# A change to a kernel

A Trainium2 kernel in Tile for eight cores. Each change is traced through the code before it is run; then its result is given, and at the end why.

## The inputs

From the reference program:

~~~python
D_MODEL = 2048
BATCH = 1
SEQ = 256
DEPTH = 2
CHUNK = 64
N_MIXERS = 2
POOL_WINDOWS = (2, 4, 8, 16)
N_POOL_GROUPS = len(POOL_WINDOWS)
POOL_GROUP_DIM = D_MODEL // N_POOL_GROUPS
HGRN_EXPAND = 128
HGRN_HEADS = D_MODEL // HGRN_EXPAND
HGRN_DK = HGRN_EXPAND
HGRN_DV = D_MODEL // HGRN_HEADS
D_FF = -(-8 * D_MODEL // (3 * 256)) * 256
N_MOD = 6
EPS = 1e-6
kernel_name = 'hybrid_pool_hgrn2_adaln_trunk'
_drawn_inputs = setup_float32
def setup_float32(seed: int = 0) -> dict:
    key = jax.random.key(0)
    ks = jax.random.split(key, 16)
    n_pool = (DEPTH + 1) // 2
    n_hgrn = DEPTH // 2
    D, G = D_MODEL, POOL_GROUP_DIM
    nrm = jax.random.normal
    f32 = jnp.float32
    return {
        'x': nrm(ks[0], (BATCH, SEQ, D), f32),
        'c': nrm(ks[1], (BATCH, D), f32),
        'norm_mix_gain': 1.0 + 0.02 * nrm(ks[2], (DEPTH, D), f32),
        'norm_ffn_gain': 1.0 + 0.02 * nrm(ks[3], (DEPTH, D), f32),
        'w_ada': 0.5 * D ** -0.5 * nrm(ks[4], (DEPTH, D, N_MOD * D), f32),
        'b_ada': 0.02 * nrm(ks[5], (DEPTH, N_MOD * D), f32),
        'pool_w': G ** -0.5 * nrm(ks[6], (n_pool, N_POOL_GROUPS, G, G), f32),
        'pool_scale': 1.0 + 0.02 * nrm(ks[7], (n_pool, D), f32),
        'hgrn_w_in': D ** -0.5 * nrm(ks[8], (n_hgrn, D, 4 * D), f32),
        'hgrn_w_out': D ** -0.5 * nrm(ks[9], (n_hgrn, D, D), f32),
        'hgrn_norm_gain': 1.0 + 0.02 * nrm(ks[10], (n_hgrn, D), f32),
        'hgrn_lb': 1.0 + 0.1 * nrm(ks[11], (DEPTH, D), f32),
        'w_ffn_in': D ** -0.5 * nrm(ks[12], (DEPTH, D, 2 * D_FF), f32),
        'w_ffn_out': D_FF ** -0.5 * nrm(ks[13], (DEPTH, D_FF, D), f32),
        'final_gain': 1.0 + 0.02 * nrm(ks[14], (D,), f32),
    }
def setup_float32(seed=0):
    import zlib
    import numpy as np
    out = dict(_drawn_inputs(seed))
    spreads = {}
    factors = {'norm_mix_gain': 5.737,
     'norm_ffn_gain': 6.68,
     'pool_scale': 8.0,
     'hgrn_norm_gain': 8.0,
     'hgrn_lb': 3.54,
     'final_gain': 2.781}
    for name, (base, spread) in spreads.items():
        noise = np.random.default_rng([zlib.crc32(name.encode()), seed]).standard_normal(out[name].shape)
        drawn = base * np.exp(spread * noise) if base else spread * noise
        out[name] = __import__('jax').numpy.asarray(drawn.astype(out[name].dtype))
    for name, factor in factors.items():
        out[name] = (out[name] * factor).astype(out[name].dtype)
    return out
def setup_inputs():
    return {k: jnp.asarray(v).astype(jnp.bfloat16) for k, v in setup_float32(0).items()}
~~~

## The kernel

This version passes the check below.

~~~python
import numpy as np
import ml_dtypes
from concourse import mybir, bass
F32 = mybir.dt.float32
BF = mybir.dt.bfloat16
ALU = mybir.AluOpType
ACT = mybir.ActivationFunctionType
AX = mybir.AxisListType
EPS = 1e-6
NL = 8
LEVELS = (64, 32, 16, 8, 4, 2, 1)
def input_shard_spec():
    return {"w_ffn_out": (None, ("core_a", "core_b", "hbm"), None)}
def _bf(a):
    return np.ascontiguousarray(a).astype(ml_dtypes.bfloat16)
def _pool_table():
    pm = np.zeros((4, 256, 256), np.float32)
    for g, w in enumerate((2, 4, 8, 16)):
        for t in range(256):
            n = min(t + 1, w)
            pm[g, t - n + 1 : t + 1, t] = 1.0 / n
            pm[g, t, t] -= 1.0
    return pm.reshape(4, 2, 128, 256).transpose(0, 2, 1, 3)
def _decay_tables():
    m = np.zeros((128, 9, 128), np.float32)
    mask = np.zeros((128, 9, 128), np.float32)
    for l, h in enumerate(LEVELS):
        for t in range(128):
            b0 = (t // (2 * h)) * 2 * h
            mid = b0 + h
            if t >= mid:
                m[mid : t + 1, 1 + l, t] = 1.0
                mask[b0:mid, 1 + l, t] = 1.0
            else:
                m[t + 1 : mid, 1 + l, t] = 1.0
    for t in range(128):
        m[t + 1 :, 0, t] = 1.0
        m[: t + 1, 8, t] = 1.0
        mask[t, 0, t] = mask[t, 8, t] = 1.0
    return m.reshape(128, 9 * 128), mask.reshape(128, 9 * 128)
def kernel(tc, ins, outs):
    import contextlib
    with contextlib.ExitStack() as ctx:
        _kernel(tc, ins, outs, ctx)
def _kernel(tc, ins, outs, ctx):
    nc = tc.nc
    V, S, T = nc.vector, nc.scalar, nc.tensor
    out = outs[0]
    ET = mybir.EngineType
    def bc(ap, n):
        return ap.unsqueeze(1).to_broadcast([ap.shape[0], n, ap.shape[1]])
    m_np, mask_np = _decay_tables()
    c_id = nc.inline_tensor(_bf(np.eye(128)), name="c_id")
    c_idf = nc.inline_tensor(np.eye(128, dtype=np.float32), name="c_idf")
    c_m = nc.inline_tensor(_bf(m_np), name="c_m")
    c_mask = nc.inline_tensor(_bf(mask_np), name="c_mask")
    c_pool = nc.inline_tensor(_bf(_pool_table()), name="c_pool")
    p_s = nc.sync.partition_id()
    p_a = nc.scalar.partition_id()
    grp_s, grp_a = p_s // 2, p_a // 2
    P = ctx.enter_context(tc.sbuf_pool(name="P", bufs=1))
    W = ctx.enter_context(tc.sbuf_pool(name="W", bufs=1))
    AD = ctx.enter_context(tc.sbuf_pool(name="AD", bufs=6))
    T2 = ctx.enter_context(tc.sbuf_pool(name="T2", bufs=2))
    T1 = ctx.enter_context(tc.sbuf_pool(name="T1", bufs=1))
    PS = ctx.enter_context(tc.psum_pool(name="PS", bufs=6))
    PX = ctx.enter_context(tc.psum_pool(name="PX", bufs=2))
    def pt(shape, dt, name):
        return P.tile(shape, dt, name=name)
    def acc(shape, name):
        return PS.tile(shape, F32, name=name, tag="acc")
    def aux(shape, name):
        return PX.tile(shape, F32, name=name, tag="aux")
    rst0 = pt([128, 8, 2], F32, "rst0")
    rsc = pt([128, 8, 2], F32, "rsc")
    rx = [[pt([128, 8, 2, 129 - h], BF, f"rx{e}{h}") for h in range(2)] for e in range(2)]
    rx.append(rx[0])
    rs = [[pt([128, 8, 1], F32, f"rs{e}{h}") for h in range(2)] for e in range(3)]
    ra = [[pt([128, 8, 2, 128], BF, f"ra{h}") for h in range(2)]] * 2
    rf = [pt([128, 8, 258], BF, f"rf{h}") for h in range(2)]
    rab = [ra[1][1][:].rearrange("p r a f -> p (r a f)")[:, 1024 * i : 1024 * i + 1024].rearrange("p (r a f) -> p r a f", r=8, a=1) for i in range(2)]
    flat = [rst0, rsc] + rx[0] + rx[1] + [t for e in rs for t in e] + ra[0] + rf
    cc = ctx.enter_context(tc.collective(replica_groups=[list(range(8))], shared_outs=[t[:] for t in flat], sems=23))
    next_sem = iter(cc.sems)
    ctx.enter_context(tc.manual_schedule(engines={ET.PE, ET.SP, ET.Activation, ET.DVE, ET.Pool}))
    def gather(dst, src):
        pat = "R p f -> S p R f" if len(dst.shape) == 3 else "R p a f -> S p R a f"
        sem = next(next_sem)
        inc = cc.remote_dma_broadcast_einops(dst[:], src[:], remote_sem=sem, repeat=pat)
        cc.wait_inc(sem, inc, acquire=[dst[:]])
    def alltoall(dst, src):
        sem = next(next_sem)
        inc = cc.remote_dma_broadcast_einops(dst[:], src[:], remote_sem=sem, rearrange="R p S a f -> S p R a f")
        cc.wait_inc(sem, inc, acquire=[dst[:]])
    idb = pt([128, 128], BF, "idb")
    idf = pt([128, 128], F32, "idf")
    onesb = pt([128, 128], BF, "onesb")
    onesf = pt([128, 128], F32, "onesf")
    mm = pt([128, 9 * 128], BF, "mm")
    mask = pt([128, 9, 128], BF, "mask")
    pm = pt([128, 2, 256], BF, "pm")
    rows_c = pt([16, 128], BF, "rows_c")
    rows_p = pt([14, 256], BF, "rows_p")
    rows_q = pt([6, 256], BF, "rows_q")
    xo = pt([128, 2, 256], BF, "xo")
    fgr = pt([128, 256], BF, "fgr")
    scr = AD.tile([128, 16, 256], BF, name="scr", tag="ada")
    xg = scr[:, 0:4, :].rearrange("p a f -> p (a f)").rearrange("p (t f) -> p t f", t=2)
    xn = scr[:, 4:8, :].rearrange("p a f -> p (a f)").rearrange("p (t f) -> p t f", t=2)
    wpool = scr[:, 8:12, :]
    dT = scr[:, 12:16, :]
    V.memset(onesb[:], 1.0)
    V.memset(onesf[:], 1.0)
    x = ins["x"]
    SL = S.dma_start
    own_a = bass.ds(p_a * 256, 256)
    SL(out=rows_c[:], in_=ins["c"][0, :].rearrange("(r f) -> r f", f=128))
    SL(out=idb[:], in_=c_id[:, :])
    SL(out=xo[:], in_=x[0, :, own_a].rearrange("(t p) f -> p t f", p=128))
    warmt = pt([128, 1], F32, "warmt")
    S.activation(warmt[:], onesf[:, 0:1], ACT.Silu)
    SL(out=rows_p[0:12, :], in_=ins["b_ada"][:, :].flatten().rearrange("(m f) -> m f", f=2048)[:, own_a])
    SL(out=rows_p[12:14, :], in_=ins["norm_mix_gain"][:, own_a])
    SL(out=pm[:], in_=c_pool[bass.ds(grp_a, 1), :, :, :].rearrange("o p t f -> p (o t) f"))
    ps = aux([128, 16], "psc")
    T.matmul(ps[:], lhsT=rows_c[:], rhs=idb[0:16, 0:16], start=True, stop=True)
    cond = pt([128, 16], BF, "cond")
    S.activation(cond[:], ps[:], ACT.Silu)
    st0 = pt([128, 2], F32, "st0")
    for t in range(2):
        junk = T1.tile([128, 256], BF, name="junk0", tag="junk0")
        S.activation(junk[:], xo[:, t, :], ACT.Square, accum_out=st0[:, t : t + 1])
    gather(rst0, st0)
    SL(out=rows_q[0:1, :], in_=ins["pool_scale"][:, own_a])
    SL(out=rows_q[1:2, :], in_=ins["hgrn_norm_gain"][:, own_a])
    SL(out=rows_q[2:4, :], in_=ins["norm_ffn_gain"][:, own_a])
    SL(out=rows_q[4:6, :], in_=ins["hgrn_lb"][:, own_a])
    SL(out=idf[:], in_=c_idf[:, :])
    DEPTH = 3
    loads = []
    def L(out, in_):
        i = nc.sync.dma_start(out=out, in_=in_)
        i = getattr(i, "ins", i)
        if len(loads) >= DEPTH:
            tc.add_manual_dep(i, loads[-DEPTH].name,
                              mybir.DependencyInfo(mybir.DependencyClass.Sync, mybir.DependencyReason.DATA), reason="bound the queue")
        loads.append(i)
    def load_sq(src, name):
        t = AD.tile([128, 16, 256], BF, name=name, tag="ada")
        for a, b in ((0, 5), (5, 10), (10, 16)):
            L(t[:, a:b, :], src[128 * a : 128 * b].rearrange("(k p) f -> p k f", p=128))
        return t
    def load_ada(l, n):
        return load_sq(ins["w_ada"][l, :, bass.ds(p_s * 256 + n * 2048, 256)], f"ada{l}{n}")
    def load_wi(l, q):
        t = W.tile([128, 2, 1408], BF, name=f"wi{l}_{q}", tag=f"wi{q}")
        src = ins["w_ffn_in"][l, q * 256 : (q + 1) * 256, :]
        def cols(c0, n):
            return src[:, bass.ds(p_s * 704 + c0, n)].rearrange("(k p) f -> p k f", p=128)
        L(t[:, :, 0:704], cols(0, 704))
        nc.sync.dma_start(out=t[:, :, 704:768], in_=cols(5632 + 640, 64))
        L(t[:, :, 768:1408], cols(5632, 640))
        return t
    wot = []
    def load_wo(l):
        wot.append(W.tile([128, 2048], BF, name=f"wot{l}", tag="wot"))
        wo = []
        for q in range(4):
            t = W.tile([128, 5, 512], BF, name=f"wo{l}_{q}", tag=f"wo{q}")
            src = ins["w_ffn_out"][l, :, q * 512 : (q + 1) * 512]
            L(t[:, 0:3, :], src[0:384, :].rearrange("(k p) f -> p k f", p=128))
            L(t[:, 3:5, :], src[384:640, :].rearrange("(k p) f -> p k f", p=128))
            if q == 0:
                L(wot[l][0:64, :], ins["w_ffn_out"][l, 640:704, :])
            wo.append(t)
        return wo
    def load_h(j):
        return load_sq(ins["hgrn_w_in"][0, :, bass.ds(p_s * 256 + 2048 * j, 256)], f"whin{j}")
    ada = {}
    L(xg, x[0, :, bass.ds(grp_s * 512, 512)].rearrange("(t p) f -> p t f", p=128))
    ada[1] = load_ada(0, 1)
    ada[2] = load_ada(0, 2)
    L(wpool, ins["pool_w"][0, bass.ds(grp_s, 1), :, bass.ds((p_s % 2) * 256, 256)].rearrange("o (k p) f -> p (o k) f", p=128))
    ada[4] = load_ada(0, 4)
    ada[3] = load_ada(0, 3)
    wi0 = [load_wi(0, q) for q in range(8)]
    wo0 = load_wo(0)
    ada[5] = load_ada(0, 5)
    ada[7] = load_ada(1, 1)
    ada[6] = load_ada(1, 0)
    whin = {1: load_h(1), 0: load_h(0)}
    L(mm[:], c_m[:, :])
    whin[2] = load_h(2)
    L(mask[:], c_mask[:, :].rearrange("p (l f) -> p l f", l=9))
    whin[3] = load_h(3)
    ada[8] = load_ada(1, 2)
    ada[10] = load_ada(1, 4)
    whout = load_sq(ins["hgrn_w_out"][0, :, bass.ds(p_s * 256, 256)], "whout")
    ada[9] = load_ada(1, 3)
    wi1 = [load_wi(1, q) for q in range(8)]
    wo1 = load_wo(1)
    ada[11] = load_ada(1, 5)
    L(fgr[:], ins["final_gain"][bass.ds(p_s * 256, 256)].partition_broadcast(128))
    modt = pt([128, 12, 2], F32, "modt")
    par = pt([128, 20, 2], F32, "par")
    def matvec(n):
        ps = aux([128, 2], f"mv{n}")
        for j in range(2):
            for k in range(16):
                T.matmul(ps[:, j : j + 1], lhsT=ada[n][:, k, j * 128 : (j + 1) * 128], rhs=cond[:, k : k + 1],
                         start=(k == 0), stop=(k == 15))
        V.tensor_add(modt[:, n, :], ps[:], par[:, n, :])
    I32 = mybir.dt.int32
    def rstd(o, i, n, w=1, E=V):
        hf = T2.tile([128, 2], F32, name="nh", tag="nh")
        a = T2.tile([128, 2], F32, name="na", tag="na")
        hf, a = hf[:, 0:w], a[:, 0:w]
        E.tensor_scalar(hf, i, 0.5 / n, 0.5 * EPS, op0=ALU.mult, op1=ALU.add)
        E.tensor_scalar(o.bitcast(I32), hf.bitcast(I32), -0.5, 0x5F3759DF - (1 << 22), op0=ALU.mult, op1=ALU.add)
        if E is V:
            for _ in range(2):
                for i in range(w):
                    c = slice(i, i + 1)
                    E.scalar_tensor_tensor(a[:, c], o[:, c], hf[:, c], o[:, c], op0=ALU.mult, op1=ALU.mult)
                for i in range(w):
                    c = slice(i, i + 1)
                    E.scalar_tensor_tensor(o[:, c], a[:, c], 1.5, o[:, c], op0=ALU.subtract, op1=ALU.mult)
            return
        for _ in range(2):
            E.tensor_tensor(a, o, o, op=ALU.mult)
            E.tensor_tensor(a, a, hf, op=ALU.mult)
            E.tensor_scalar(a, a, 1.5, None, op0=ALU.subtract)
            E.tensor_tensor(o, a, o, op=ALU.mult)
    def warm(n):
        ps = aux([128, 128], "warm")
        for i in range(n):
            T.matmul(ps[:], lhsT=onesb[:], rhs=onesb[:], start=True, stop=True)
    ps = aux([128, 2, 14], "psp")
    for s_ in range(2):
        T.matmul(ps[:, s_, :], lhsT=rows_p[:, s_ * 128 : (s_ + 1) * 128], rhs=idb[0:14, 0:14], start=True, stop=True)
    V.tensor_copy(par[:, 0:14, :].rearrange("p r s -> p s r"), ps[:])
    xT = [pt([128, 2, 256], F32, f"xT{i}") for i in range(2)] * 2
    for ct in range(2):
        ps = acc([128, 256], "psxo")
        for t in range(2):
            T.matmul(ps[:, t * 128 : (t + 1) * 128], lhsT=xo[:, t, ct * 128 : (ct + 1) * 128], rhs=idb[:], start=True, stop=True)
        V.tensor_copy(xT[0][:, ct, :], ps[:])
    matvec(1)
    s0o = pt([128, 2], F32, "s0o")
    V.scalar_tensor_tensor(s0o[:], modt[:, 1, :], 1.0, par[:, 12, :], op0=ALU.add, op1=ALU.mult)
    gather(rsc, s0o)
    ss0 = pt([128, 2], F32, "ss0")
    r0 = pt([128, 2], F32, "r0")
    V.tensor_reduce(ss0[:], rst0[:].rearrange("p r t -> p t r"), axis=AX.X, op=ALU.add)
    rstd(r0[:], ss0[:], 2048.0, 2)
    for t in range(2):
        V.tensor_scalar(xn[:, t, :], xg[:, t, :], r0[:, t : t + 1], None, op0=ALU.mult)
    warm(20)
    psd = []
    for ct in range(4):
        ps = acc([128, 256], "psd")
        for t in range(2):
            T.matmul(ps[:], lhsT=xn[:, t, ct * 128 : (ct + 1) * 128], rhs=pm[:, t, :], start=(t == 0), stop=(t == 1))
        psd.append(ps)
    s0 = pt([128, 2, 2], F32, "s0")
    S.copy(s0[:], rsc[:, bass.ds(grp_a * 2, 2), :])
    for ct in range(4):
        V.tensor_scalar(dT[:, ct, :], psd[ct][:], s0[:, ct // 2, ct % 2 : ct % 2 + 1], None, op0=ALU.mult)
    ps = aux([128, 2, 6], "psq")
    for s_ in range(2):
        T.matmul(ps[:, s_, :], lhsT=rows_q[:, s_ * 128 : (s_ + 1) * 128], rhs=idb[0:6, 0:6], start=True, stop=True)
    V.tensor_copy(par[:, 14:20, :].rearrange("p r s -> p s r"), ps[:])
    matvec(2)
    g0 = pt([128, 2], F32, "g0")
    V.tensor_mul(g0[:], modt[:, 2, :], par[:, 14, :])
    for ot in range(2):
        ps = acc([128, 256], "psy")
        for ct in range(4):
            T.matmul(ps[:], lhsT=wpool[:, ct, ot * 128 : (ot + 1) * 128], rhs=dT[:, ct, :], start=(ct == 0), stop=(ct == 3))
        V.scalar_tensor_tensor(xT[1][:, ot, :], ps[:], g0[:, ot : ot + 1], xT[0][:, ot, :], op0=ALU.mult, op1=ALU.add)
    def scale_of(n, gain):
        s_ = pt([128, 2], F32, f"scale{n}")
        V.scalar_tensor_tensor(s_[:], modt[:, n, :], 1.0, par[:, gain, :], op0=ALU.add, op1=ALU.mult)
        return s_
    def send_x(e, xt, s_, shn, h):
        sl = slice(h * 128, h * 128 + 128)
        pay = T1.tile([128, 2, 129 - h], BF, name=f"pay{e}{h}", tag=f"pay{h}")
        for ct in range(2):
            V.tensor_scalar(pay[:, ct, 0:128], xt[:, ct, sl], s_[:, ct : ct + 1], None, op0=ALU.mult)
        if h == 0:
            V.tensor_copy(pay[:, :, 128], modt[:, shn, :])
        gather(rx[e][h], pay)
        sq = T1.tile([128, 2, 128], BF, name="sq", tag=f"sq{h}")
        S.activation(sq[:], xt[:, :, sl], ACT.Square)
        def stats():
            ps = aux([128, 1], "psst")
            for ct in range(2):
                T.matmul(ps[:], lhsT=sq[:, ct, :], rhs=onesb[:, 0:1], start=(ct == 0), stop=(ct == 1))
            stt = T1.tile([128, 1], F32, name=f"stt{e}{h}", tag=f"stt{h}")
            V.tensor_copy(stt[:], ps[:])
            gather(rs[e][h], stt)
        return stats
    def rstat(e, h):
        r = pt([128, 1], F32, f"r{e}{h}")
        sr = pt([128, 1], F32, f"sr{e}{h}")
        E = V if (e, h) in ((0, 0), (0, 1), (1, 0), (2, 1)) else nc.gpsimd
        rv = rs[e][h][:].rearrange("p r o -> p (r o)")
        if E is V:
            V.tensor_reduce(sr[:], rv, axis=AX.X, op=ALU.add)
        else:
            t4 = T2.tile([128, 4], F32, name="t4", tag="t4")
            E.tensor_tensor(t4[:], rv[:, 0:4], rv[:, 4:8], op=ALU.add)
            E.tensor_tensor(t4[:, 0:2], t4[:, 0:2], t4[:, 2:4], op=ALU.add)
            E.tensor_tensor(sr[:], t4[:, 0:1], t4[:, 1:2], op=ALU.add)
        rstd(r[:], sr[:], 2048.0, 1, E)
        dg = T1.tile([128, 128], F32, name="dg", tag=f"dg{h}")
        E.tensor_scalar(dg[:], idf[:], r[:], None, op0=ALU.mult)
        return dg
    def rbcast(dg, h):
        ps = aux([128, 128], "psR")
        T.matmul(ps[:], lhsT=onesf[:], rhs=dg[:], start=True, stop=True)
        R = T1.tile([128, 128], F32, name=f"R{h}", tag=f"R{h}")
        S.copy(R[:], ps[:])
        return R
    class Ffn:
        def __init__(self, l, e, wi, wo):
            self.l, self.e, self.wi, self.wo = l, e, wi, wo
            self.bias = pt([128, 6, 2], F32, f"bias{l}")
            self.u, self.R, self.ps, self.snd = {}, {}, {}, {}
            self.late = None
        def start(self, h):
            if h == 0:
                nc.gpsimd.memset(wot[self.l][64:128, :].bitcast(F32), 0.0)
            self.u[h] = T2.tile([128, 6, 128], BF, name=f"u{self.l}{h}", tag="et")
            V.memset(self.u[h][64:128, 5, :], 0.0)
        def bank(self, h, j):
            n = 129 - h
            self.ps[h, j] = acc([128, 2, n] if j < 5 else [128, n], f"psf{h}")
        def mms(self, h, j, k0, k1, first=True):
            ps = self.ps[h, j]
            for k in range(k0, k1):
                rhs = rx[self.e][h][:, k // 2, k % 2, :]
                w = self.wi[k // 2][:, k % 2, :]
                if j < 5:
                    for ab in range(2):
                        T.matmul(ps[:, ab, :], lhsT=w[:, ab * 768 + j * 128 : ab * 768 + j * 128 + 128], rhs=rhs, start=(k == 0 and ab == 0 and first), stop=(k == 15 and ab == 1), skip_group_check=True)
                else:
                    T.matmul(ps[:], lhsT=w[:, 640:768], rhs=rhs, start=(k == 0 and first), stop=(k == 15), skip_group_check=True)
        def evac(self, h, j):
            ps, R, bias, u = self.ps[h, j], self.R[h], self.bias, self.u[h]
            m = 128 if j < 5 else 64
            t = T2.tile([128, 2, 128], F32, name="tf", tag="tf")
            if j < 5:
                if h == 0:
                    V.tensor_copy(bias[:, j, :], ps[:, :, 128])
                V.tensor_tensor(t[:], ps[:, :, 0:128], bc(R[:], 2), op=ALU.mult)
            else:
                for ab in range(2):
                    lo = 64 * ab
                    if h == 0:
                        V.tensor_copy(bias[0:64, 5, ab : ab + 1], ps[lo : lo + 64, 128:129])
                    V.tensor_tensor(t[0:64, ab, :], ps[lo : lo + 64, 0:128], R[lo : lo + 64, :], op=ALU.mult)
            sg = T2.tile([128, 128], F32, name="sg", tag="sg")
            S.activation(sg[0:m], t[0:m, 0, :], ACT.Silu, bias=bias[0:m, j, 0:1])
            self.flush()
            self.late = lambda: V.scalar_tensor_tensor(u[0:m, j, :], t[0:m, 1, :], bias[0:m, j, 1:2], sg[0:m], op0=ALU.add, op1=ALU.mult)
        def flush(self):
            if self.late:
                self.late()
                self.late = None
        def tile(self, h, j):
            self.bank(h, j)
            self.mms(h, j, 0, 16)
        def out(self, h, q, mid=None, act=None):
            self.flush()
            if q == 0:
                self.snd[h] = T1.tile([128, 8, 2, 128], BF, name=f"snd{self.l}{h}", tag="snd")
            ps = acc([128, 4, 128], f"pso{h}")
            u = self.u[h]
            for o in range(4):
                for k in range(4):
                    T.matmul(ps[:, o, :], lhsT=self.wo[q][:, k, o * 128 : (o + 1) * 128], rhs=u[:, k, :], start=(k == 0 and o == 0), stop=False, skip_group_check=True)
            if mid:
                mid()
            for o in range(4):
                c0 = q * 512 + o * 128
                T.matmul(ps[:, o, :], lhsT=self.wo[q][:, 4, o * 128 : (o + 1) * 128], rhs=u[:, 4, :], start=False, stop=False, skip_group_check=True)
                T.matmul(ps[:, o, :], lhsT=wot[self.l][:, c0 : c0 + 128], rhs=u[:, 5, :], start=False, stop=True, skip_group_check=True)
            dst = self.snd[h][:, 2 * q : 2 * q + 2, :, :].rearrange("p a b f -> p (a b) f")
            if act is None:
                act = q % 2 == 1
            if act:
                S.copy(dst, ps[:])
            else:
                V.tensor_copy(dst, ps[:])
            if q == 3:
                alltoall(ra[self.l][h], self.snd[h])
        def out_ct(self, h, ct, r0, r1, act):
            self.flush()
            if ct == 0 and r0 == 0:
                self.snd[h] = T1.tile([128, 2, 8, 1, 128], BF, name=f"snd{self.l}{h}", tag="snd")
            ps = acc([128, r1 - r0, 128], f"pso{h}")
            u = self.u[h]
            for r in range(r0, r1):
                c0 = (2 * r + ct) * 128
                for k in range(5):
                    T.matmul(ps[:, r - r0, :], lhsT=self.wo[c0 // 512][:, k, c0 % 512 : c0 % 512 + 128], rhs=u[:, k, :], start=(k == 0), stop=False)
                T.matmul(ps[:, r - r0, :], lhsT=wot[self.l][:, c0 : c0 + 128], rhs=u[:, 5, :], start=False, stop=True)
            dst = self.snd[h][:, ct, r0:r1, 0, :]
            if act:
                S.copy(dst, ps[:])
            else:
                V.tensor_copy(dst, ps[:])
            if r1 == 8:
                alltoall(rab[ct], self.snd[h][:, ct])
    def ffn_red(h, xi, xo_, g_):
        ps = aux([128, 2, 128], f"psr{h}")
        for s_ in range(8):
            T.matmul(ps[:], lhsT=idb[:], rhs=ra[0][h][:, s_, :, :], start=(s_ == 0), stop=(s_ == 7))
        sl = slice(h * 128, h * 128 + 128)
        for ct in range(2):
            V.scalar_tensor_tensor(xo_[:, ct, sl], ps[:, ct, :], g_[:, ct : ct + 1], xi[:, ct, sl], op0=ALU.mult, op1=ALU.add)
    matvec(4)
    sf0 = scale_of(4, 16)
    matvec(3)
    stats = [send_x(0, xT[1], sf0, 3, h) for h in range(2)]
    for s_ in stats:
        s_()
    warm(20)
    f0 = Ffn(0, 0, wi0, wo0)
    dgs = [rstat(0, h) for h in range(2)]
    f0.start(0)
    f0.start(1)
    b0 = acc([128, 3, 129], "psf0")
    f0.ps[0, 0], f0.ps[0, 5] = b0[:, 0:2], b0[:, 2]
    for j in range(1, 5):
        f0.bank(0, j)
    pair = [aux([128, 2, 2, 128], "pair"), acc([128, 2, 2, 128], "pair1")]
    for j in range(4):
        f0.ps[1, j] = pair[j // 2][:, j % 2]
    for q in range(8):
        for j in (0, 5, 1, 2, 3, 4):
            f0.mms(0, j, 2 * q, 2 * q + 2, first=(j != 5))
            if q == 7 and j:
                if j == 5:
                    f0.evac(0, 0)
                f0.evac(0, j)
        if q >= 1:
            for j in range(4):
                f0.mms(1, j, 0 if q == 1 else 2 * q, 2 * q + 2, first=(j % 2 == 0))
        if q == 2:
            f0.R = {h: rbcast(dgs[h], h) for h in range(2)}
    for j in range(4):
        f0.evac(1, j)
    f0.tile(1, 4)
    f0.evac(1, 4)
    for q in range(4):
        f0.out(0, q)
    f0.tile(1, 5)
    f0.evac(1, 5)
    matvec(5)
    matvec(7)
    sm1 = scale_of(7, 13)
    f0.out(1, 0)
    ffn_red(0, xT[1], xT[2], modt[:, 5, :])
    matvec(6)
    stats = send_x(1, xT[2], sm1, 6, 0)
    f0.out(1, 1, stats)
    dg = rstat(1, 0)
    hb = pt([128, 4, 2], F32, "hb")
    hbh = pt([128, 4, 2], F32, "hbh")
    hbn = pt([128, 2], F32, "hbn")
    omh = pt([128, 2], F32, "omh")
    lbh = pt([128, 2], F32, "lbh")
    hng = pt([128, 2], F32, "hng")
    tiny = pt([128, 1], F32, "tiny")
    V.memset(tiny[:], 1e-30)
    dlb = pt([128, 2], F32, "dlb")
    V.tensor_sub(dlb[:], par[:, 19, :], par[:, 18, :])
    S.activation(dlb[:], dlb[:], ACT.Tanh, scale=0.5)
    V.tensor_scalar(omh[:], dlb[:], -0.25, 0.25, op0=ALU.mult, op1=ALU.add)
    V.tensor_scalar(lbh[:], dlb[:], 0.25, 0.75, op0=ALU.mult, op1=ALU.add)
    V.tensor_scalar(hng[:], par[:, 15, :], 0.5, None, op0=ALU.mult)
    kc = pt([128, 2, 128], BF, "kc")
    vts = [pt([128, 2, 128], BF, f"vt{h}") for h in range(2)]
    class Mix:
        def __init__(self, h):
            self.h, self.ps, self.z = h, {}, {}
            self.cross = 7 * h
        def proj(self, j, mid=None):
            ps = self.ps[j] = acc([128, 2, 129 - self.h], f"psh{self.h}")
            for hd in range(2):
                if mid and hd == 1:
                    mid()
                for k in range(16):
                    T.matmul(ps[:, hd, :], lhsT=whin[j][:, k, hd * 128 : (hd + 1) * 128], rhs=rx[1][self.h][:, k // 2, k % 2, :],
                             start=(k == 0), stop=(k == 15))
        def hbias(self, j):
            if self.h == 0:
                V.tensor_copy(hb[:, j, :], self.ps[j][:, :, 128])
                if j in (1, 3):
                    V.tensor_scalar(hbh[:, j, :], hb[:, j, :], 0.5, None, op0=ALU.mult)
                if j == 3:
                    V.tensor_mul(hbn[:], hb[:, 3, :], hng[:])
        def zed(self, j):
            if j != 1:
                self.hbias(j)
            z = self.z[j] = T1.tile([128, 2, 128], F32, name=f"z{j}", tag=f"z{j}")
            V.tensor_tensor(z[:], self.ps[j][:, :, 0:128], bc(self.R[:], 2), op=ALU.mult)
        def tanh(self, o, j):
            for hd in range(2):
                S.activation(o[:, hd, :], self.z[j][:, hd, :], ACT.Tanh, scale=0.5, bias=hbh[:, j, hd : hd + 1])
        def gate(self):
            self.zed(1)
            ef = T1.tile([128, 2, 128], F32, name="ef", tag="ef")
            self.tanh(ef, 1)
            for hd in range(2):
                V.tensor_scalar(ef[:, hd, :], ef[:, hd, :], omh[:, hd : hd + 1], lbh[:, hd : hd + 1], op0=ALU.mult, op1=ALU.add)
            self.lf = self.z[1]
            S.activation(self.lf[:], ef[:], ACT.Ln, bias=tiny[:])
            S.activation(warmt[:], onesf[:, 0:1], ACT.Exp)
            self.kb = T2.tile([128, 2, 128], BF, name="kb", tag="kb")
            V.tensor_scalar(self.kb[:], ef[:], -1.0, 1.0, op0=ALU.mult, op1=ALU.add)
        def qin(self):
            self.zed(0)
            self.qb = T2.tile([128, 2, 128], BF, name="qb", tag="qb")
            for hd in range(2):
                S.activation(self.qb[:, hd, :], self.z[0][:, hd, :], ACT.Identity, bias=hb[:, 0, hd : hd + 1])
        def vin(self):
            self.zed(2)
            self.vtb = T2.tile([128, 2, 128], BF, name="vtb", tag="vtb")
            for hd in range(2):
                S.activation(self.vtb[:, hd, :], self.z[2][:, hd, :], ACT.Identity, bias=hb[:, 2, hd : hd + 1])
        def vtrans(self):
            pv = aux([128, 2, 128], "pv")
            for hd in range(2):
                T.matmul(pv[:, hd, :], lhsT=self.vtb[:, hd, :], rhs=idb[:], start=True, stop=True)
            V.tensor_copy(vts[self.h][:], pv[:])
        def decay(self):
            hi = T1.tile([128, 2, 128], BF, name="hi", tag="hi")
            lo = T1.tile([128, 2, 128], BF, name="lo", tag="lo")
            ps2 = aux([128, 2, 128], "psl")
            for hd in range(2):
                T.transpose(ps2[:, hd, :], self.lf[:, hd, :], idf[:])
            V.tensor_copy(hi[:], ps2[:])
            V.tensor_sub(lo[:], ps2[:], hi[:])
            self.hl = (hi, lo)
        def decay2(self):
            self.et = []
            for hd in range(2):
                et = T2.tile([128, NL, 128], BF, name="et", tag="et")
                for b in range(2):
                    pe = acc([128, 512], "pe")
                    for i, w_ in enumerate(self.hl):
                        T.matmul(pe[:], lhsT=w_[:, hd, :], rhs=mm[:, 128 * self.h + 512 * b : 128 * self.h + 512 * b + 512], start=(i == 0), stop=(i == 1))
                    S.activation(et[:, 4 * b : 4 * b + 4, :].rearrange("p a f -> p (a f)"), pe[:], ACT.Exp)
                self.et.append(et)
        def outgate(self):
            self.zed(3)
            self.eg = T1.tile([128, 2, 128], F32, name="eg", tag="eg")
            self.tanh(self.eg, 3)
        def outgate2(self):
            self.gz, self.sg = self.z[3], self.eg
            for hd in range(2):
                S.activation(self.gz[:, hd, :], self.z[3][:, hd, :], ACT.Identity, scale=hng[:, hd : hd + 1], bias=hbn[:, hd : hd + 1])
        def outgate3(self):
            V.scalar_tensor_tensor(self.sg[:], self.eg[:], 1.0, self.gz[:], op0=ALU.add, op1=ALU.mult)
        def keys(self, hd):
            et = self.et[hd]
            if hd == 0:
                self.sm, self.sab, self.ke, self.qe, self.pss = [], [], [], [], {}
            ke = T2.tile([128, NL, 128], BF, name="ke", tag="ke")
            V.tensor_tensor(ke[:], et[:], bc(self.kb[:, hd, :], NL), op=ALU.mult)
            qe = T2.tile([128, NL, 128], BF, name="qe", tag="qe")
            V.tensor_tensor(qe[:], et[:], bc(self.qb[:, hd, :], NL), op=ALU.mult)
            self.ke.append(ke)
            self.qe.append(qe)
            if self.h == 0:
                V.tensor_copy(kc[:, hd, :], ke[:, self.cross, :])
        def scores(self, hd):
            ke, qe = self.ke[hd], self.qe[hd]
            self.pss[hd] = [acc([128, 4, 128], "pss") for b in range(2)]
            for l in range(8):
                pe = self.pss[hd][l // 4]
                if l != self.cross:
                    T.matmul(pe[:, l % 4, :], lhsT=ke[:, l, :], rhs=qe[:, l, :], start=True, stop=True)
                else:
                    T.matmul(pe[:, l % 4, :], lhsT=self.kb[:, hd, :], rhs=self.qb[:, hd, :], start=True, stop=True)
            if self.h == 1:
                pab = aux([128, 128], "pab")
                T.matmul(pab[:], lhsT=kc[:, hd, :], rhs=qe[:, 7, :], start=True, stop=True)
                sab = T2.tile([128, 128], BF, name="sab", tag="sab")
                S.copy(sab[:], pab[:])
                self.sab.append(sab)
        def masks(self, hd):
            sm = T2.tile([128, NL, 128], BF, name="sm", tag="sm")
            for b in range(2):
                V.tensor_tensor(sm[:, 4 * b : 4 * b + 4, :], self.pss[hd][b][:], mask[:, self.h + 4 * b : self.h + 4 * b + 4, :], op=ALU.mult)
            self.sm.append(sm)
        def mix(self):
            po = self.po = acc([128, 2, 128], f"po{self.h}")
            for hd in range(2):
                for l in range(8):
                    T.matmul(po[:, hd, :], lhsT=self.sm[hd][:, l, :], rhs=vts[self.h][:, hd, :], start=(l == 0), stop=(l == 7 and self.h == 0))
                if self.h == 1:
                    T.matmul(po[:, hd, :], lhsT=self.sab[hd][:], rhs=vts[0][:, hd, :], start=False, stop=True)
            ssn = self.ssn = T2.tile([128, 2], F32, name="ssn", tag="ssn")
            for hd in range(2):
                so = T1.tile([128, 128], F32, name="so", tag="so")
                S.activation(so[:], po[:, hd, :], ACT.Square, accum_out=ssn[:, hd : hd + 1])
        def norm(self):
            rn = T2.tile([128, 2], F32, name="rn", tag="rn")
            rstd(rn[:], self.ssn[:], 128.0, 2)
            self.on = T1.tile([128, 2, 128], BF, name="on", tag="on")
            for hd in range(2):
                S.activation(self.on[:, hd, :], self.po[:, hd, :], ACT.Copy, scale=rn[:, hd : hd + 1])
        def send(self):
            pn = aux([128, 2, 128], "pn")
            for hd in range(2):
                T.matmul(pn[:, hd, :], lhsT=self.on[:, hd, :], rhs=idb[:], start=True, stop=True)
            og8 = T1.tile([128, 258], BF, name=f"og{self.h}", tag=f"og{self.h}")
            V.memset(og8[:, 256:258], 0.0)
            V.tensor_tensor(og8[:, 0:256].rearrange("p (a f) -> p a f", a=2), pn[:], self.sg[:], op=ALU.mult)
            gather(rf[self.h], og8)
    def w_out(h):
        sl = slice(h * 128, h * 128 + 128)
        ps = aux([128, 2, 128], "pw")
        for ct in range(2):
            for k in range(16):
                T.matmul(ps[:, ct, :], lhsT=whout[:, k, ct * 128 : (ct + 1) * 128], rhs=rf[h][:, k // 2, (k % 2) * 128 : (k % 2) * 128 + 128], start=(k == 0), stop=(k == 15))
        for ct in range(2):
            V.scalar_tensor_tensor(xT[3][:, ct, sl], ps[:, ct, :], modt[:, 8, ct : ct + 1], xT[2][:, ct, sl], op0=ALU.mult, op1=ALU.add)
    A, B = Mix(0), Mix(1)
    f0.out(1, 2, act=False)
    f0.out(1, 3, act=False)
    A.proj(1)
    A.hbias(1)
    A.R = rbcast(dg, 0)
    A.gate()
    A.proj(0, A.decay)
    A.qin()
    A.decay2()
    A.keys(0)
    A.proj(2, lambda: ffn_red(1, xT[1], xT[2], modt[:, 5, :]))
    A.scores(0)
    stats = send_x(1, xT[2], sm1, 6, 1)
    A.keys(1)
    A.masks(0)
    matvec(8)
    A.scores(1)
    stats()
    dg = rstat(1, 1)
    A.vin()
    A.masks(1)
    A.proj(3, A.vtrans)
    A.outgate()
    A.mix()
    matvec(10)
    sf1 = scale_of(10, 17)
    A.outgate2()
    A.norm()
    A.outgate3()
    B.proj(1)
    B.R = rbcast(dg, 1)
    A.send()
    B.gate()
    B.proj(0)
    B.qin()
    B.proj(2, B.decay)
    B.vin()
    matvec(9)
    B.decay2()
    B.keys(0)
    w_out(0)
    stats = send_x(2, xT[3], sf1, 9, 0)
    B.keys(1)
    B.vtrans()
    B.scores(0)
    B.masks(0)
    B.scores(1)
    stats()
    B.masks(1)
    B.proj(3)
    B.outgate()
    B.mix()
    dgf = pt([128, 2, 128], BF, "dgf")
    f1 = Ffn(1, 2, wi1, wo1)
    ssf = pt([128, 2, 2], F32, "ssf")
    def final_sum(h, ct):
        sl = slice(h * 128, h * 128 + 128)
        ps = aux([128, 128], "psfin")
        T.matmul(ps[:], lhsT=xT[3][:, ct, sl], rhs=idf[:], start=True, stop=False)
        for s_ in range(8):
            T.matmul(ps[:], lhsT=rab[ct][:, s_, 0, :] if h else ra[1][h][:, s_, ct, :], rhs=dgf[:, ct, :], start=False, stop=(s_ == 7))
        if ct == 0:
            payf[h] = T1.tile([128, 258], BF, name=f"payf{h}", tag=f"og{h}")
        junk = T1.tile([128, 128], BF, name="junkf", tag="junk0")
        S.activation(junk[:], ps[:], ACT.Square, accum_out=ssf[:, h, ct : ct + 1])
        V.tensor_mul(payf[h][:, 128 * ct : 128 * ct + 128], ps[:], fgr[:, 128 * ct : 128 * ct + 128])
    payf = {}
    def final_send(h):
        pay = payf[h]
        V.tensor_add(pay[:, 256:257], ssf[:, h, 0:1], ssf[:, h, 1:2])
        V.scalar_tensor_tensor(pay[:, 257:258], ssf[:, h, 0:1], ssf[:, h, 1:2], pay[:, 256:257], op0=ALU.add, op1=ALU.subtract)
        gather(rf[h], pay)
    epst = pt([128, 1], F32, "epst")
    V.memset(epst[:], EPS)
    def finish(h):
        rr = pt([128, 1], F32, f"rr{h}")
        ss = pt([128, 1], F32, f"ss{h}")
        V.tensor_reduce(ss[:], rf[h][:, :, 256:258], axis=AX.XY, op=ALU.add)
        S.activation(ss[:], ss[:], ACT.Sqrt, bias=epst[:], scale=1.0 / 2048.0)
        V.reciprocal(rr[:], ss[:])
        of = AD.tile([128, 16, 256], BF, name=f"of{h}", tag="ada")
        for i, q in enumerate((nc.sync, nc.scalar)):
            V.tensor_scalar(of[:, 4 * i : 4 * i + 4, :], rf[h][:, 4 * i : 4 * i + 4, 0:256], rr[:], None, op0=ALU.mult)
            q.dma_start(out=out[0, h * 128 : (h + 1) * 128, 1024 * i : 1024 * i + 1024], in_=of[:, 4 * i : 4 * i + 4, :].rearrange("p r f -> p (r f)"))
    f1.start(0)
    for j in range(5):
        f1.bank(0, j)
    def part(q0, q1):
        for q in range(q0, q1):
            for j in range(5):
                f1.mms(0, j, 2 * q, 2 * q + 2)
    part(0, 1)
    B.outgate2()
    B.norm()
    S.activation(warmt[:], onesf[:, 0:1], ACT.Silu)
    B.outgate3()
    part(1, 2)
    B.send()
    dg = rstat(2, 0)
    part(2, 6)
    w_out(1)
    stats = send_x(2, xT[3], sf1, 9, 1)
    f1.R[0] = rbcast(dg, 0)
    part(6, 7)
    stats()
    for j in range(5):
        f1.mms(0, j, 14, 16)
        f1.evac(0, j)
    f1.tile(0, 5)
    f1.evac(0, 5)
    f1.flush()
    dg = rstat(2, 1)
    f1.start(1)
    f1.tile(1, 0)
    f1.tile(1, 1)
    f1.out(0, 0)
    f1.R[1] = rbcast(dg, 1)
    f1.evac(1, 0)
    f1.evac(1, 1)
    for q in range(1, 4):
        f1.out(0, q)
    for j in range(2, 6):
        f1.tile(1, j)
        f1.evac(1, j)
    matvec(11)
    f1.flush()
    S.activation(warmt[:], onesf[:, 0:1], ACT.Sqrt)
    for ct in range(2):
        V.tensor_scalar(dgf[:, ct, :], idf[:], modt[:, 11, ct : ct + 1], None, op0=ALU.mult)
    f1.out_ct(1, 0, 0, 4, True)
    f1.out_ct(1, 0, 4, 8, False)
    final_sum(0, 0)
    final_sum(0, 1)
    final_send(0)
    f1.out_ct(1, 1, 0, 4, True)
    f1.out_ct(1, 1, 4, 6, True)
    f1.out_ct(1, 1, 6, 8, False)
    finish(0)
    final_sum(1, 0)
    warm(20)
    final_sum(1, 1)
    final_send(1)
    finish(1)
~~~

## The check

Each version is built for the chip and then run in the instruction-level simulator with its race detector on. The run must end, and the outputs must be finite and agree with the reference within bounds. A version can fail by a data race, a semaphore race, a deadlock, NaN or inf, wrong values, a read of memory that it has not written, or a refusal by the build. The simulator fills memory that was never written with NaN and refuses most reads of bytes that still belong to an earlier tile. Tile gives a tile its slot at its first write; tiles of one tag take their slots in the order in which the code first writes them, while other ready work may be reordered; a deadlock over slots is found when the kernel is built. The race detector takes semaphore waits and drains, with what follows from them, as order. Queue order serves between TensorE's matmuls and transposes, except in the row-tile case below; on another engine it does not order a compute instruction's write after an earlier compute instruction's read, whatever the distance. It also counts as data races, when nothing orders them, two engines on one PSUM bank and 32-partition quadrant, reads included; two matmuls from different row tiles of one tiling mode into one bank and quadrant; and two Pool instructions in which different Q7 cores both read or both write the same 16 partitions, the cores being counted from each operand's start partition. A wait on an engine's compute instruction covers its earlier compute instructions. Most reads of SBUF or PSUM bytes last written under another tensor's name are refused, padding included.

## Change 1, to the kernel above

~~~diff
--- before.py
+++ after.py
@@ -116,7 +116,7 @@
     own_a = bass.ds(p_a * 256, 256)
     SL(out=rows_c[:], in_=ins["c"][0, :].rearrange("(r f) -> r f", f=128))
     SL(out=idb[:], in_=c_id[:, :])
-    SL(out=xo[:], in_=x[0, :, own_a].rearrange("(t p) f -> p t f", p=128))
+    nc.sync.dma_start(out=xg, in_=x[0, :, bass.ds(grp_s * 512, 512)].rearrange("(t p) f -> p t f", p=128))
     warmt = pt([128, 1], F32, "warmt")
     S.activation(warmt[:], onesf[:, 0:1], ACT.Silu)
     SL(out=rows_p[0:12, :], in_=ins["b_ada"][:, :].flatten().rearrange("(m f) -> m f", f=2048)[:, own_a])
@@ -127,6 +127,7 @@
     cond = pt([128, 16], BF, "cond")
     S.activation(cond[:], ps[:], ACT.Silu)
     st0 = pt([128, 2], F32, "st0")
+    S.copy(xo[:], xg[:, :, bass.ds((p_a % 2) * 256, 256)])
     for t in range(2):
         junk = T1.tile([128, 256], BF, name="junk0", tag="junk0")
         S.activation(junk[:], xo[:, t, :], ACT.Square, accum_out=st0[:, t : t + 1])
@@ -135,7 +136,6 @@
     SL(out=rows_q[1:2, :], in_=ins["hgrn_norm_gain"][:, own_a])
     SL(out=rows_q[2:4, :], in_=ins["norm_ffn_gain"][:, own_a])
     SL(out=rows_q[4:6, :], in_=ins["hgrn_lb"][:, own_a])
-    SL(out=idf[:], in_=c_idf[:, :])
     DEPTH = 3
     loads = []
     def L(out, in_):
@@ -177,7 +177,6 @@
     def load_h(j):
         return load_sq(ins["hgrn_w_in"][0, :, bass.ds(p_s * 256 + 2048 * j, 256)], f"whin{j}")
     ada = {}
-    L(xg, x[0, :, bass.ds(grp_s * 512, 512)].rearrange("(t p) f -> p t f", p=128))
     ada[1] = load_ada(0, 1)
     ada[2] = load_ada(0, 2)
     L(wpool, ins["pool_w"][0, bass.ds(grp_s, 1), :, bass.ds((p_s % 2) * 256, 256)].rearrange("o (k p) f -> p (o k) f", p=128))
@@ -189,6 +188,7 @@
     ada[7] = load_ada(1, 1)
     ada[6] = load_ada(1, 0)
     whin = {1: load_h(1), 0: load_h(0)}
+    L(idf[:], c_idf[:, :])
     L(mm[:], c_m[:, :])
     whin[2] = load_h(2)
     L(mask[:], c_mask[:, :].rearrange("p (l f) -> p l f", l=9))
@@ -231,7 +231,7 @@
             E.tensor_tensor(a, a, hf, op=ALU.mult)
             E.tensor_scalar(a, a, 1.5, None, op0=ALU.subtract)
             E.tensor_tensor(o, a, o, op=ALU.mult)
-    def warm(n):
+    def warm(n, aux=aux):
         ps = aux([128, 128], "warm")
         for i in range(n):
             T.matmul(ps[:], lhsT=onesb[:], rhs=onesb[:], start=True, stop=True)
@@ -448,7 +448,7 @@
         if q >= 1:
             for j in range(4):
                 f0.mms(1, j, 0 if q == 1 else 2 * q, 2 * q + 2, first=(j % 2 == 0))
-        if q == 2:
+        if q == 4:
             f0.R = {h: rbcast(dgs[h], h) for h in range(2)}
     for j in range(4):
         f0.evac(1, j)
@@ -632,12 +632,13 @@
             V.scalar_tensor_tensor(xT[3][:, ct, sl], ps[:, ct, :], modt[:, 8, ct : ct + 1], xT[2][:, ct, sl], op0=ALU.mult, op1=ALU.add)
     A, B = Mix(0), Mix(1)
     f0.out(1, 2, act=False)
-    f0.out(1, 3, act=False)
     A.proj(1)
     A.hbias(1)
     A.R = rbcast(dg, 0)
     A.gate()
-    A.proj(0, A.decay)
+    A.proj(0)
+    f0.out(1, 3, act=False)
+    A.decay()
     A.qin()
     A.decay2()
     A.keys(0)
@@ -645,15 +646,17 @@
     A.scores(0)
     stats = send_x(1, xT[2], sm1, 6, 1)
     A.keys(1)
-    A.masks(0)
-    matvec(8)
-    A.scores(1)
-    stats()
+    def mid_a():
+        stats()
+        A.scores(1)
+    A.proj(3, mid_a)
     dg = rstat(1, 1)
     A.vin()
+    A.masks(0)
+    A.vtrans()
     A.masks(1)
-    A.proj(3, A.vtrans)
     A.outgate()
+    matvec(8)
     A.mix()
     matvec(10)
     sf1 = scale_of(10, 17)
@@ -671,25 +674,26 @@
     matvec(9)
     B.decay2()
     B.keys(0)
+    B.keys(1)
     w_out(0)
     stats = send_x(2, xT[3], sf1, 9, 0)
-    B.keys(1)
     B.vtrans()
     B.scores(0)
+    B.scores(1)
     B.masks(0)
-    B.scores(1)
-    stats()
+    B.proj(3, lambda: stats())
     B.masks(1)
-    B.proj(3)
     B.outgate()
     B.mix()
     dgf = pt([128, 2, 128], BF, "dgf")
     f1 = Ffn(1, 2, wi1, wo1)
     ssf = pt([128, 2, 2], F32, "ssf")
-    def final_sum(h, ct):
+    def final_sum(h, ct, fill=None):
         sl = slice(h * 128, h * 128 + 128)
         ps = aux([128, 128], "psfin")
         T.matmul(ps[:], lhsT=xT[3][:, ct, sl], rhs=idf[:], start=True, stop=False)
+        if fill:
+            fill()
         for s_ in range(8):
             T.matmul(ps[:], lhsT=rab[ct][:, s_, 0, :] if h else ra[1][h][:, s_, ct, :], rhs=dgf[:, ct, :], start=False, stop=(s_ == 7))
         if ct == 0:
@@ -770,7 +774,6 @@
     f1.out_ct(1, 1, 6, 8, False)
     finish(0)
     final_sum(1, 0)
-    warm(20)
-    final_sum(1, 1)
+    final_sum(1, 1, lambda: warm(20, acc))
     final_send(1)
     finish(1)
~~~

### Trace

1. Hunks in order.
(a) The `xo` DMA on the ACT queue goes; `xg` (bytes of `scr`, tag `ada`) is loaded at that place on SP, outside `L`.
(b) New `S.copy(xo[:], xg[:, :, bass.ds((p_a % 2) * 256, 256)])`.
(c) The ACT load of `idf` goes.
(d) `L(xg, ...)` goes.
(e) `L(idf[:], ...)` appears after `whin` 1 and 0.
(f) `warm` takes its allocator as a parameter.
(g) `rbcast` moves from q==2 to q==4.
(h) `f0.out(1, 3)` moves behind `A.proj(0)`; `A.decay` leaves proj's middle.
(i) `A.proj(3)` moves forward, with `stats` and `scores(1)` in its middle; `masks`, `vtrans`, `matvec(8)` move.
(j) `B.keys(1)`, `scores(1)`, `stats` move.
(k) `final_sum` takes a `fill`; `warm(20, acc)` runs inside the last group.

2. Hunks a, b, d: are the copied columns right? `xg` is 4×256 = 1024 elements viewed as [128, 2, 512], filled from columns grp·512. Core 5: grp 2, columns 1024..1535, offset (5%2)·256 = 256, giving 1280..1535; the old slice began at 5·256 = 1280. Core 0 gives 0..255, core 7 gives 1792..2047. The end is at most 512, so it is in bounds. The copy is bf16 to bf16, which is exact. The operand is SBUF on ScalarE, with a register offset in the free dimension, as in `rsc[:, bass.ds(grp_a * 2, 2), :]`. Who writes those bytes first? The SP DMA, under the name `scr`, traced earlier. `xo` is then read by the Square on ACT and by the `psxo` matmuls, both after its traced write.

3. Does the new reader of `scr` collide with a later owner? `ada7` is the seventh `ada` tile and takes a slot only after the release of an earlier one; a release depends on all accessors, the ACT copy included. `scr` is still first written before `ada1`. Closed.

4. Hunks c, e: can the later `idf` load wait on something that waits for `idf`? First reader: `rstat(0, 0)`, through `E.tensor_scalar(dg[:], idf[:], ...)` on DVE. On SP, in front of it: `xg`, `ada1, ada2`, `wpool`, `ada4, ada3`, wi0, wo0, `ada5`, `ada7, ada6, whin1, whin0`. With six slots, scr, ada1, ada2, ada4, ada3, ada5 fill them. `ada7` needs `matvec(1)`, `ada6` needs `matvec(2)`, `whin1` scr (last read by the `psy` matmuls), `whin0` `matvec(4)`. All of these stand before `rstat(0, 0)` in PE and DVE order, and none reads `idf` (`psxo`, `psp`, `psq` use `idb`). wi0 and wo0 are first tiles of their tags in W. The first load needing `ada3` is `whin2`, after `idf`. So there is no cycle; DVE only stalls. The manual dependency goes to `loads[-3]`, an earlier DMA. The later readers (the other `rstat` calls, `A.decay`, `B.decay`, `dgf`, `final_sum`) come further on.

5. Hunk g: while DVE waits for `idf`, can PE reach q==4? The `mms` at q 0..3 need `rx`, wi0 and banks. acc: `b0`, four banks and `pair1` make 6. aux: `pair` first written at q==1, leaving one slot for the two `psR` in turn, each freed by `S.copy`. `f0.R` is first read in `evac(0, 0)` at q==7, after q==4. Closed.

6. Hunk h: order around `out(1, 3)`. PE: out(1,2), proj(1), psR, proj(0), out(1,3), then the transposes. acc use: P1 is freed by `zed(1)`, P0 is held until `qin`, and pso takes a third. DVE: hbias(1), gate, snd copy, hi/lo, qin; each waits on PE or ACT work standing earlier. The `et` tag (2 buffers) holds u00 and u01; u01's last read is `out(1, 3)`, and the first new `et` is written in `decay2`, afterwards. Had `decay2` preceded `out(1, 3)` that would be a cycle; it does not. The alltoall into `ra[0][1]` still precedes `ffn_red(1, ...)` in `A.proj(2)`, and the sequence of gathers is unchanged: ra[0][1], rx[1][1], rs[1][1]. So semaphore assignment is unchanged too, 23 in all.

7. Hunk i: does acc overflow? The four `pe` tiles are freed by Exp on ACT. Live afterwards: P2 (until `vin`) 1, pss[0] 2, P3 1, pss[1] 2: exactly 6. The last pss is obtained once `pe`, P0 and pso are free, none of which waits on `vin` or `masks`. DVE in order: keys(0), ffn_red, send_x, keys(1), stt copy, zed(2), masks(0), vts copy, masks(1), zed(3). PE: proj(2), scores(0), proj(3) hd 0, psst, scores(1), proj(3) hd 1, pv, matvec(8), mix. scores(1) needs keys(1), which needs ACT's exps, and `kb` and `qb`, written earlier. vts needs `vtb`, which needs P2. `po` is the seventh and follows the release of P2. No cycle.

8. Does the middle of proj(3) disturb accumulation? psst and pss lie in other banks than P3; per the Trainium skill's PSUM page `first_mm` clears only its own bank and quadrants. hd 1's start clears the bits of hd 0, whose group is already finished. The data stay.

9. `matvec(8)`: `modt[:, 8]` is first read in `w_out(0)`, later. Does a load need ada8's slot sooner? After ada8 come ada10 (from ada6), whout (ada8, `matvec(8)`), ada9 (ada10, `matvec(10)`), ada11 (whin1, `B.proj(1)`); whout needs ada8's slot, but is first read in `w_out(0)`, after `matvec(8)`. `whin3` takes ada5's slot, freed by `matvec(5)`, so proj(3) has its weights.

10. Hunk j: acc in B: pss 4 and P3 1, after P2 and `pe` are freed. aux in order: pw, pv, pab, pab, psst; pv is freed by DVE, pab by ACT, neither waiting on psst. `sq` on ACT comes before the sab copies and needs only `xT[3]`. DVE: keys 0 and 1, w_out, send_x, vts, masks(0), stt, masks(1); PE issues pw, pv, scores, proj(3) hd 0, psst: consistent. `ke`/`qe` have two buffers, and A's were read in `A.scores`. The lambda runs at once, with `stats` from `send_x(2, ..., 0)`; `rstat(2, 0)` comes later. Gather order is the same: rx[2][0], rs[2][0], rf[1].

11. Does another core overwrite `rx[0][0]` early through `rx[2][0]`? The sender runs `send_x(2, ..., 0)` after `w_out(0)`, which reads every core's `rf[0]`, each sent after that core's FFN 0. Unmoved.

12. Hunks f, k: `warm(20, acc)` gets an `acc` tile, a bank other than the aux `psfin`. The open `psfin` group keeps its bits, and TensorE writes serve in queue order. The slots are freed by the copies of `out_ct`. `matvec` and others keep the outer `aux`, as only warm's parameter shadows it. The warm result is unread.

13. Weighing: no fault was found. The riskiest points are the `idf` load behind slot waits, closed by `matvec(4)` standing before `rstat(0, h)`, and the six acc banks at `mid_a`, closed by the exact count. The ACT copy of `xg` is ordered by the release of `scr`. The forecast is that the version passes.

Verdict before the run: it passes the check (chance of passing: 86 in 100).

### Result

The version passed the check.

## Why change 1 passed

A near version read memory that it had not written, or went out of bounds:

~~~text
concourse.bass_interp.WorkerFailure: Worker process crashed during simulation: 1 (exit code 1), 2 (exit code 1), 4 (exit code 1), 6 (exit code 1), 7 (exit code 1), 8 (exit code 1)
Worker 1 raised RuntimeError: Attempt to read data for sbuf tensor scr_152 (id: 34) accessed memory that's uninitialized
(The other workers' errors are in this exception's `raised`, and on stderr.)
~~~

From that version to this one:

~~~diff
--- before.py
+++ after.py
@@ -117,4 +117,5 @@
     SL(out=rows_c[:], in_=ins["c"][0, :].rearrange("(r f) -> r f", f=128))
     SL(out=idb[:], in_=c_id[:, :])
+    nc.sync.dma_start(out=xg, in_=x[0, :, bass.ds(grp_s * 512, 512)].rearrange("(t p) f -> p t f", p=128))
     warmt = pt([128, 1], F32, "warmt")
     S.activation(warmt[:], onesf[:, 0:1], ACT.Silu)
@@ -177,5 +178,4 @@
         return load_sq(ins["hgrn_w_in"][0, :, bass.ds(p_s * 256 + 2048 * j, 256)], f"whin{j}")
     ada = {}
-    L(xg, x[0, :, bass.ds(grp_s * 512, 512)].rearrange("(t p) f -> p t f", p=128))
     ada[1] = load_ada(0, 1)
     ada[2] = load_ada(0, 2)
~~~

The easiest break is the new `S.copy(xo[:], xg[:, :, bass.ds((p_a % 2) * 256, 256)])`. It now fills `xo` from `xg`, a view of `scr`, so the load of `xg` must be traced before it. The added `nc.sync.dma_start(out=xg, ...)` stands ahead of the copy, so the copy takes a true dependency on that DMA across the SP and ACT queues.

The near version has the same copy but traces `L(xg, ...)` only after `ada = {}`, further down. Tile orders an access after those traced before it, so nothing made the copy wait for data. Its run ends with "sbuf tensor scr_152 ... memory that's uninitialized". The message names the tile, not the reader; the copy is the one, since of the printed readers of `scr` it alone is traced ahead of `L(xg, ...)`, and the two versions differ only in where that load stands and in its leaving `L`.

In the kernel before the change, `xo` had its own ACT load, and the printed readers of `xg` (the `xn` scaling) come after `L(xg, ...)`, so the late place was harmless there.

The deciding rule, that dependencies follow the traced access history, comes from the code's order and Tile's description; the message confirms the effect. The copied columns also agree: an offset of 0 or 256 within 512.

On a chip. No chip run of this version is shown, and a pass in the simulator leaves that open.

The trace in hindsight. The forecast was right. Step 2 decided it: it asked "Who writes those bytes first?" and closed on the SP DMA being "traced earlier", which is exactly what separates the two versions. No step is found false in a way that changes the forecast. Step 6's aside that `decay2` ahead of `out(1, 3)` "would be a cycle" is not shown by the code: the second `et` write on ACT would wait for the last read of u01, but the matmuls of `out(1, 3)` on PE wait for none of those exps, so a stall is all that follows from the printed lines. The recounts hold: six `ada` slots with `whin2` on `ada3`, six acc banks at `mid_a`, and 23 gathers and alltoalls against `sems=23`. Step 13 credits the slot release for ordering the copy; that covers the later overwrite, while the read after write rests on step 2. The pass settles, for the simulator, the doubts over the late `idf` load, the full acc pool and the warm-up matmuls inside the open `psfin` group.

To carry over. When a change makes a tile's view the source of a new, earlier read, check that the load writing those bytes is also traced before that read; a load left at its old, later place gives the read nothing to wait for.
